# A change to a kernel

A Trainium2 kernel in raw Bass for eight cores. Each change is traced through the code before it is run; then its result is given, and at the end why.

## The inputs

From the reference program:

~~~python
D_MODEL = 2048
BATCH = 2
SEQ = 8192
DEPTH = 1
CHUNK = 64
D_MIX = D_MODEL
CONV_WIDTH = D_MIX // 2
CONV_HEADS = 8
CONV_HEAD_DIM = CONV_WIDTH // CONV_HEADS
CONV_K = 3
POOL_WIDTH = D_MIX - CONV_WIDTH
POOL_WINDOWS = (2, 4, 8, 16)
N_POOL_GROUPS = len(POOL_WINDOWS)
POOL_GROUP_DIM = POOL_WIDTH // N_POOL_GROUPS
IN_PROJ_WIDTH = 3 * CONV_WIDTH + POOL_WIDTH
D_FF = ((8 * D_MODEL // 3 + 255) // 256) * 256
EPS = 1e-6
kernel_name = "hybrid_shortconv_multiscale_pool_block"
def setup_inputs(seed: int = 0) -> dict:
    key = jax.random.key(seed)
    ks = jax.random.split(key, 16)
    L = DEPTH
    def nrm(k, shape, fan_in):
        return jax.random.normal(k, shape, jnp.float32) * (fan_in ** -0.5)
    def gain(k, shape):
        return 1.0 + 0.05 * jax.random.normal(k, shape, jnp.float32)
    return {
        "x": jax.random.normal(ks[0], (BATCH, SEQ, D_MODEL), jnp.float32),
        "ln_mix_pre": gain(ks[1], (L, D_MODEL)),
        "w_in": nrm(ks[2], (L, D_MODEL, IN_PROJ_WIDTH), D_MODEL),
        "conv_w": nrm(ks[3], (L, CONV_K, CONV_WIDTH), CONV_K),
        "pool_w": nrm(ks[4], (L, N_POOL_GROUPS, POOL_GROUP_DIM, POOL_GROUP_DIM), POOL_GROUP_DIM),
        "pool_scale": gain(ks[5], (L, POOL_WIDTH)),
        "w_out": nrm(ks[6], (L, D_MIX, D_MODEL), D_MIX),
        "ln_mix_post": gain(ks[7], (L, D_MODEL)),
        "ln_ffn_pre": gain(ks[8], (L, D_MODEL)),
        "w_gate": nrm(ks[9], (L, D_MODEL, D_FF), D_MODEL),
        "w_up": nrm(ks[10], (L, D_MODEL, D_FF), D_MODEL),
        "w_down": nrm(ks[11], (L, D_FF, D_MODEL), D_FF),
        "ln_ffn_post": gain(ks[12], (L, D_MODEL)),
    }
~~~

## The kernel

This version passes the check below. Parts that the changes do not touch are left out, as marked.

~~~python
import numpy as np
import concourse.bass as bass
import concourse.mybir as mybir
from concourse.bass_utils import run_bass_kernel_spmd
from contextlib import ExitStack
F32 = mybir.dt.float32
BF16 = mybir.dt.bfloat16
AF = mybir.ActivationFunctionType
ALU = mybir.AluOpType
N_CORES = 8
D = 2048
KC = 16
TT = 512
# ... lines 14 to 17 left out
FC = 44
EPS = 1e-6
NCONST = 160
C_G0, C_G1, C_G2, C_G3, C_CONV, C_PSC, C_INV = 0, 16, 32, 48, 64, 88, 96
STD_P = 3
class Count:
    def __init__(self, sem):
        self.sem, self.n, self.value = sem, 0, {}
    def tick(self, *events):
        self.n += 1
        for ev in events:
            self.value[ev] = self.n
        return 1
# ... lines 31 to 35 left out
    def at(self, *event):
        return self.value[event] if PASS["real"] else 1
# ... lines 38 to 41 left out
    def then_inc(self, sem, n):
        return self
class Queue:
    def __init__(self, engine):
        self.engine, self.past = engine, {}
    def wait_ge(self, sem, value):
        if self.engine is None or self.past.get(sem.name, 0) >= value:
            return
        self.past[sem.name] = value
        self.engine.wait_ge(sem, value)
    def matmul(self, out, **kw):
        return self.engine.matmul(out, **kw) if self.engine is not None else Nothing()
# ... lines 54 to 65 left out
class Ring:
    def __init__(self, slots):
        self.slots, self.turn, self.of, self.before, self.holder = list(slots), 0, {}, {}, {}
# ... lines 69 to 81 left out
        self.of[key], self.before[key] = s, self.holder.get(s)
        self.holder[s] = key
        return s
    def give(self, *key):
        self.kept.discard(self.of[key])
# ... lines 87 to 106 left out
    assert ns == KC
    return plan, list(range(ng, KC))
STD_PLAN, STD_REST = std_plan()
# ... lines 110 to 118 stand in the diff
N_CONV_GU = 24
STD_F = [list(range(STD_P)), list(range(STD_P - 1, -1, -1))]
HALVES = [[(f, e2) for f in STD_F[par] for e2 in range(2)] for par in range(2)]
# ... lines 122 to 137 left out
    slot, before, before_sums, before_isums, turn, holder = {}, {}, [], [], [0, 1, 2, 3, 4], {}
# ... lines 139 to 157 left out
def build_program():
# ... lines 159 to 161 left out
    consts_d = nc.dram_tensor("consts", [128, NCONST], F32, kind="ExternalInput").ap()
# ... lines 163 to 172 left out
    with ExitStack() as es:
        def sb(name, shape, dt):
            return es.enter_context(nc.sbuf_tensor(name, shape, dt))
        def count(name):
            return Count(es.enter_context(nc.semaphore(name)))
        XG = sb("XG", [128, 56, TT], BF16)
        F0 = sb("F0", [128, FC, TT], BF16)
        F1 = sb("F1", [128, FC, TT], BF16)
        units = [sb(f"unit{i}", [128, 4096], BF16) for i in range(5)]
        Tt = [sb(f"tt{i}", [128, TT], F32) for i in range(10)]
        consts = sb("constsb", [128, NCONST], F32)
        ones = sb("ones", [128, 128], BF16)
        carry_cu = sb("carry_cu", [128, 8, 2], F32)
        carry_v = sb("carry_v", [128, 8, 16], F32)
# ... lines 187 to 189 left out
        small = sb("small", [128, 64], F32)
        banks = [es.enter_context(nc.psum_tensor(f"bank{i}", [128, TT], F32)) for i in range(8)]
        mm, ac, dv = count("mm_done"), count("act_done"), count("vec_done")
# ... lines 193 to 196 left out
        y_out = [count(f"y_out{i}") for i in range(8)]
# ... lines 198 to 202 left out
        consts_in, poolw_in, halo_in = count("consts_in"), count("poolw_in"), count("halo_in")
        every = [mm, ac, dv, *unit_in, *x_in[0], *x_in[1], *x1_out[0], *x1_out[1], *x1_back, *y_out, *y_end, *chunk_in.values(), *next_in, *rs_io, *conv,
                 consts_in, poolw_in, halo_in]
        block = es.enter_context(nc.Block())
        bank_ring, sq_ring, sc_ring = Ring(range(8)), Ring(range(4)), Ring((4, 5))
        gt_ring = Ring((0, 1, 2, 3, 4, 5, 6, 9))
        rings = [bank_ring, sq_ring, sc_ring, gt_ring]
        def ps(*key):
            return banks[bank_ring.of[key]]
# ... lines 212 to 220 left out
        def f32v(ap):
            return ap.bitcast(F32).rearrange("p a b -> p (a b)")
# ... lines 223 to 228 left out
        def ffv(par, i):
            if par:
                lo = 2 * i if i < 4 else 2 * i + 4
# ... lines 232 to 235 left out
        def ffv2(par, n):
            if par == 0:
                t, lo = XG, 32 + 4 * n if n < 6 else 4 * n
            else:
                t, lo = F0, 4 * n if n < 2 else 4 * n + 4
            return t[:, lo:lo + 4, :].bitcast(F32).rearrange("p (k a) b -> p k (a b)", a=2)
        def xs(k, where=0):
            return f32v(F0[:, 12 + 2 * k:14 + 2 * k, :]) if where == 0 else f32v(XG[:, 16 + 2 * k:18 + 2 * k, :])
        def xs2(n, where=0):
            t = F0[:, 12 + 4 * n:16 + 4 * n, :] if where == 0 else XG[:, 16 + 4 * n:20 + 4 * n, :]
# ... lines 246 to 250 left out
        def nxb(i):
            return f32v((F0, F1)[i // 2][:, 40 + 2 * (i % 2):42 + 2 * (i % 2), :])
        def mov(i):
# ... lines 254 to 259 stand in the diff
        def ffa(par, f):
            return (F0, F1)[par][:, f, :]
        def unit(st):
# ... lines 263 to 269 left out
        def XB(lo):
            return XG[:, lo:lo + 8, :]
        IT1, IT2, IT3 = F0[:, 36:44, :], F1[:, 20:28, :], F0[:, 28:36, :]
        def IT4(lo, hi):
            if hi <= 4:
                return F1[:, 28 + lo:28 + hi, :]
            t = Tt[lo // 2 - 2][:].bitcast(BF16).rearrange("p (k n) -> p k n", n=TT)
            return t[:, lo % 2:lo % 2 + hi - lo, :]
# ... lines 278 to 280 left out
        def tensor_program(q):
            def bank(*key, keep=False):
                b = bank_ring.take(*key, keep=keep)
                old = bank_ring.before[key]
                if old is not None and ac.has("bank", *old):
                    q.wait_ge(ac.sem, ac.at("bank", *old))
                if old is not None and dv.has("bank", *old):
                    q.wait_ge(dv.sem, dv.at("bank", *old))
                return banks[b]
# ... lines 290 to 293 left out
            def first_norm(t):
                b = bank("x_stat", t, keep=True)
                for kc in range(KC):
                    src = ac if kc % 2 == 0 else dv
                    q.wait_ge(src.sem, src.at("x_sq", t, kc))
                    ones_mm(b[:], sqv("x_sq", t, kc), kc == 0, kc == KC - 1).then_inc(
                        mm.sem, mm.tick(("x_stat", t, kc), ("sq", "x_sq", t, kc)))
                bank_ring.give("x_stat", t)
            def in_stage(p):
# ... lines 303 to 309 left out
                def halos(s, keep=False):
# ... lines 311 to 317 left out
                    i.then_inc(mm.sem, mm.tick(("halo", s)))
                def M(s, part):
                    par, j = SEQ[s]
                    if p == 0 and s == 0:
# ... lines 322 to 324 left out
                        for two in (cols(s)[:2], cols(s)[2:]):
                            unit_ready(two[0][1])
                            for k in range(KC):
                                q.wait_ge(dv.sem, dv.at("xg", p, par, k))
                                for name, st, col in two:
                                    i = q.matmul(bs[name][:], lhsT=wv(st, k, col), rhs=xg(par, k), start=k == 0, stop=k == KC - 1)
                                    if k == KC - 1:
                                        i.then_inc(mm.sem, mm.tick(("in", p, s, name)))
                    else:
                        for name, st, col in cols(s)[2 * part:2 * part + 2]:
# ... lines 335 to 340 left out
                            if par == 1 and name == "B":
                                done += [("unit", "in", p, j, 0), ("unit", "in", p, j, 1)]
                            i.then_inc(mm.sem, mm.tick(*done))
# ... lines 344 to 353 stand in the diff
                    b = bank("in", p, s, name)
                    unit_ready(st)
                    for k in range(KC):
# ... lines 357 to 362 left out
                    i.then_inc(mm.sem, mm.tick(*done))
                def seven(s):
                    j = SEQ[s][1]
                    st, z = ("in", p, j, 0), j % 2
                    unit_ready(st)
                    if p == 0:
                        halos(s, keep=True)
                    a = bank("ia", p, j, keep=True)
                    product(a, quad(st, 0), xgk(0), True, ("iP1", p, j))
                    b = bank("ib", p, j)
# ... lines 373 to 375 left out
                    q.wait_ge(ac.sem, ac.at("is1", p, j))
# ... lines 377 to 380 left out
                    q.wait_ge(ac.sem, ac.at("is5", p, j))
                    q.wait_ge(dv.sem, dv.at("iS4", p, j))
                    product(b, quad(st, 0), xgk(24), False, ("iP3", p, j))
                    q.wait_ge(ac.sem, ac.at("ih2", p, j))
# ... lines 385 to 392 left out
                    if p == 0:
                        bank_ring.give("halo", s)
                for s in range(16):
                    if SEQ[s][1] >= J0:
                        if SEQ[s][0] == 0:
# ... lines 398 to 409 left out
                    M(s, 1)
            def head_stats(p, s):
                par, j = SEQ[s]
# ... lines 413 to 431 stand in the diff
                    ones_mm(b[:], sqv("yp_sq", p, s, e2), e2 == 0, e2 == 1).then_inc(
                        mm.sem, mm.tick(("pst", p, s, e2), ("sq", "yp_sq", p, s, e2)))
            def acc_stats(what, p, par):
                b = bank(what, p, par)
                q.wait_ge(dv.sem, dv.at("acc_out", what, p, par))
                ones_mm(b[:], sqv("acc_out", what, p, par), True, True).then_inc(
                    mm.sem, mm.tick((what, p, par), ("sq", "acc_out", what, p, par)))
            def chain_stat(p, par, i):
                b = bank("cst", p, par, keep=True) if i == 0 else ps("cst", p, par)
                q.wait_ge(ac.sem, ac.at("x1_sq", p, par, i))
                ones_mm(b[:], csq(i), i == 0, i == KC - 1).then_inc(mm.sem, mm.tick(("cst", p, par, i)))
                if i == KC - 1:
                    bank_ring.give("cst", p, par)
            def out_tile(p, par):
                def block(i, lo, hi):
                    st = ("out", p, par, i // 2)
                    b = bank("out", p, par, i) if lo == 0 else ps("out", p, par, i)
                    unit_ready(st)
                    w = unit(st)[:, :].rearrange("p (k n) -> p k n", n=256)
                    for k in range(lo, hi):
                        q.wait_ge(dv.sem, dv.at("mixed", p, par, k))
                        inst = q.matmul(b[:], lhsT=w[:, k, (i % 2) * 128:(i % 2 + 1) * 128], rhs=mixed(par, k),
                                        start=k == 0, stop=k == KC - 1)
# ... lines 455 to 470 stand in the diff
                    if par == 1 and 3 <= i < 11:
                        chain_stat(p, 0, 2 * (i - 3))
                        chain_stat(p, 0, 2 * (i - 3) + 1)
            def std_tile(p, par):
                m = 0
                for f in STD_F[par]:
                    for e2 in range(2):
                        for z in range(2):
                            st = std_unit(p, par, f, z)
                            b = bank("std", p, par, f, e2, z)
                            unit_ready(st)
                            for h in range(2):
                                for k in range(8 * h, 8 * h + 8):
                                    o = (2 * e2 + h) * 1024 + (k % 8) * 128
                                    q.wait_ge(dv.sem, dv.at("xf", p, par, k))
                                    i = q.matmul(b[:], lhsT=unit(st)[:, o:o + 128], rhs=xg(par, k), start=k == 0, stop=k == KC - 1)
                                if h == 1:
                                    i.then_inc(mm.sem, mm.tick(("std", p, par, f, e2, z), ("unit", *st)))
# ... lines 489 to 494 left out
            def product(b, lhs, rhs, first, *done):
# ... lines 496 to 498 left out
                i.then_inc(mm.sem, mm.tick(*done))
            def xgk(lo):
                return lambda k: XG[:, lo + k, :]
            def gu_fast(p):
                for n in range(NG + 1):
# ... lines 504 to 530 left out
                    if p == 0 and 2 <= n < 34:
# ... lines 532 to 534 left out
                        ones_mm(b[:], sqv("nx_sq", t, kc), kc == 0, kc == KC - 1).then_inc(
                            mm.sem, mm.tick(("nx_stat", t, kc), ("sq", "nx_sq", t, kc)))
                        if kc == KC - 1:
                            bank_ring.give("nx_stat", t)
            def dn_tile(p, par):
                for c in range(8):
                    bs = [bank("dn", p, par, 2 * c), bank("dn", p, par, 2 * c + 1)]
                    for ch in range(3):
# ... lines 543 to 546 left out
                        for e2 in range(2):
# ... lines 548 to 554 left out
                            i.then_inc(mm.sem, mm.tick(*done))
# ... lines 556 to 562 left out
            i.then_inc(mm.sem, mm.tick(("halo_stat",)))
# ... lines 564 to 574 left out
        def scalar_program(q):
            def act(func, out, in_, *done, scale=1.0, bias=0.0):
                if func == AF.Copy:
                    return q.activation(out=out, in_=in_, func=func).then_inc(ac.sem, ac.tick(*done))
                return q.activation(out=out, in_=in_, func=func, scale=scale, bias=bias).then_inc(ac.sem, ac.tick(*done))
            def rsqrt(bank_key, n, out, *done):
                cols = out.shape[1]
                act(AF.Ln, out, ps(*bank_key)[:, 0:cols], ("bank", *bank_key), scale=1.0 / n, bias=EPS)
                q.wait_ge(ac.sem, ac.n)
                act(AF.Exp, out, out, *done, scale=-0.5)
            def sq_take(*key, lo=0):
                sq_ring.take(*key, lo=lo)
                old = sq_ring.before[key]
                if old is not None:
                    src = mm if mm.has("sq", *old) else dv
                    q.wait_ge(src.sem, src.at("sq", *old))
                return sqv(*key)
# ... lines 592 to 603 left out
            def first_norm(t):
                for kc in range(KC):
                    if kc % 2 == 0:
                        out = sq_take("x_sq", t, kc)
                        q.wait_ge(x_in[0][kc // 2].sem, x_in[0][kc // 2].at("x", t, kc // 2))
                        act(AF.Square, out, xs(kc), ("x_sq", t, kc))
                    else:
                        sq_ring.take("x_sq", t, kc)
# ... lines 612 to 636 stand in the diff
                    cu = wide(0)
                    if j < J0:
                        q.wait_ge(mm.sem, mm.at("in", p, s, "C"))
# ... lines 640 to 653 stand in the diff
                            q.wait_ge(dv.sem, dv.at("pp", p, s - 1))
                        act(AF.Copy, small[:, 0:2], ps("halo", s)[:, 14:16], ("haloC", s))
                    else:
                        if s >= 1:
                            q.wait_ge(dv.sem, dv.at("pp", p, s - 1))
                        q.wait_ge(ac.sem, ac.at("carry_cu", t - 1, j))
                        act(AF.Copy, cu[:, 0:2], carry_cu[:, j, :], ("cu0", p, s))
                    if t < NTILE - 1:
                        q.wait_ge(dv.sem, dv.at("cu", p, s))
                        if t > 0:
                            q.wait_ge(ac.sem, ac.at("cu0", p, s))
                        act(AF.Copy, carry_cu[:, j, :], cu[:, TT:TT + 2], ("carry_cu", t, j))
# ... lines 666 to 680 stand in the diff
                        act(AF.Copy, vb[:, 0:16], carry_v[:, j, :], ("v0", p, s))
# ... lines 682 to 687 stand in the diff
                    if p == 0 and s == 1:
# ... lines 689 to 699 stand in the diff
                rsqrt((what, p, par), D, out[:], (what, p, par))
            def evac(what, p, par, i, out):
                key = (what, p, par, i)
                q.wait_ge(mm.sem, mm.at(*key))
                if i == 0:
                    act(AF.Square, Tt[2][:], ps(*key)[:], ("e_sq", *key))
                else:
                    sq = sq_take("e_sq", *key)
                    act(AF.Square, sq, ps(*key)[:], ("e_sq", *key))
                act(AF.Copy, out, ps(*key)[:], ("e", *key), ("bank", *key))
                if i == KC - 1:
                    sq_ring.take("acc_out", {"out": "rs1", "dn": "rs3"}[what], p, par)
            def evac_out(p, par, i):
                if par == 1:
                    q.wait_ge(dv.sem, dv.at("x1", p, 0, i))
                elif i < 2:
                    q.wait_ge(dv.sem, dv.at("y", p, 15))
                elif i < 4:
                    q.wait_ge(dv.sem, dv.at("mixed", p, 1, 7))
                else:
                    q.wait_ge(dv.sem, dv.at("mixed", p, 1, 15))
                    q.wait_ge(mm.sem, mm.at("yp", p, 15, 1))
# ... lines 722 to 725 left out
                evac("out", p, par, i, mov(i))
            def chain_sq(p, par, i):
# ... lines 728 to 730 left out
                act(AF.Square, csq(i), xs(i, par), ("x1_sq", p, par, i))
            def chain_rsqrt(p, par):
                q.wait_ge(mm.sem, mm.at("cst", p, par, KC - 1))
                rsqrt(("cst", p, par), D, Tt[1][:], ("rs2", p, par))
# ... lines 735 to 743 stand in the diff
                    if par == 1 and i == 10:
                        chain_rsqrt(p, 0)
                    if par == 1 and 1 <= i < 9:
# ... lines 747 to 751 left out
            def std_tile(p, par):
                def silu(n):
                    f, e2 = HALVES[par][n]
# ... lines 755 to 757 left out
                    elif par == 1:
                        q.wait_ge(dv.sem, dv.at("ff", p, 0, 4 + n))
                    q.wait_ge(mm.sem, mm.at("std", p, par, f, e2, 0))
                    act(AF.Silu, Tt[(4, 9)[n % 2]][:], ps("std", p, par, f, e2, 0)[:], ("silu", p, par, n),
# ... lines 762 to 850 left out
        def vector_program(q):
            def tt(out, in0, in1, op, *done):
                return q.tensor_tensor(out=out, in0=in0, in1=in1, op=op).then_inc(dv.sem, dv.tick(*done))
            def stt(out, in0, scalar, in1, op1, *done):
                return q.scalar_tensor_tensor(out=out, in0=in0, scalar=scalar, in1=in1, op0=ALU.mult, op1=op1).then_inc(
                    dv.sem, dv.tick(*done))
            def own():
                q.wait_ge(dv.sem, dv.n)
            def first_norm(t):
                for kc in range(1, KC, 2):
# ... lines 861 to 865 left out
                    tt(sqv("x_sq", t, kc), xs(kc), xs(kc), ALU.mult, ("x_sq", t, kc))
                q.wait_ge(ac.sem, ac.at("x_rs", t))
                for kc in range(KC):
                    stt(xg(t, kc), xs(kc), cst(C_G0 + kc), Tt[t][:], ALU.mult, ("xg", 0, t, kc))
            def heads(p, s):
                par, j = SEQ[s]
                q.wait_ge(ac.sem, ac.at("head", p, s))
                q.wait_ge(dv.sem, dv.at("y", p, s))
# ... lines 874 to 881 stand in the diff
                    if p == 1 and par == 1 and c < 8:
# ... lines 883 to 890 stand in the diff
                    if j < J0:
                        q.wait_ge(ac.sem, ac.at("C", p, s))
                        C, u = mov(0), ps("in", p, s, "u")
                    elif par == 0:
                        q.wait_ge(dv.sem, dv.at("ic11", p, j))
                        C, u = mov(0), ps("ia", p, j)
                    else:
                        q.wait_ge(dv.sem, dv.at("ic22", p, j))
                        C, u = Tt[6], Tt[9]
                    if j < J0 or par == 0:
                        q.wait_ge(mm.sem, mm.at("in", p, s, "u"))
                    if s >= 1 and 2 * p + SEQ[s - 1][0] < NTILE - 1:
                        q.wait_ge(ac.sem, ac.at("carry_cu", 2 * p + SEQ[s - 1][0], SEQ[s - 1][1]))
                    if s >= 1:
                        q.wait_ge(dv.sem, dv.at("pp", p, s - 1))
                    held = ("bank", "in", p, s, "u") if j < J0 else ("bank", "ia", p, j) if par == 0 else ("cu", p, s)
                    tt(cu[:, 2:2 + TT], C[:, :], u[:, :], ALU.mult, ("cu", p, s), held)
                    if t == 0:
                        q.wait_ge(ac.sem, ac.at("haloC", s))
                        tt(cu[:, 0:2], small[:, 0:2], ps("halo", s)[:, 30:32], ALU.mult, ("cu0", p, s), ("bank", "halo", s))
                    own()
                    q.tensor_scalar(out=pp, in0=cu[:, 2:2 + TT], scalar1=cst(C_CONV + 16 + j), scalar2=None, op0=ALU.mult).then_inc(
                        dv.sem, dv.tick(("pp0", p, s)))
                    if t > 0:
                        q.wait_ge(ac.sem, ac.at("cu0", p, s))
                    own()
# ... lines 917 to 925 stand in the diff
                    q.wait_ge(dv.sem, dv.at("pp", p, s))
# ... lines 927 to 959 stand in the diff
                    if j >= J0 + 2:
                        q.wait_ge(mm.sem, mm.at("iP6", p, j - 2))
                    tt(SQ(z, 0), quad(st, 2), quad(st, 3), ALU.add, ("iS1", p, j))
                    own()
                    tt(SQ(z, 1), SQ(z, 0), quad(st, 0), ALU.subtract, ("iS2", p, j))
                def fold(j):
                    st, z = ("in", p, j, 0), j % 2
                    q.wait_ge(mm.sem, mm.at("iP1", p, j))
                    q.wait_ge(dv.sem, dv.at("iS2", p, j))
# ... lines 969 to 974 stand in the diff
                                q.wait_ge(y_out[n].sem, y_out[n].at("y", 0, 1, n))
                        tt(IT3, XB(24), XB(16), ALU.subtract, ("iT3", p))
                    q.wait_ge(mm.sem, mm.at("iP2", p, j))
                    q.wait_ge(ac.sem, ac.at("is1", p, j))
                    tt(mov(0), ps("ic", p, j)[:], mov(0), ALU.add, ("ic11", p, j), ("bank", "ic", p, j))
                    q.wait_ge(mm.sem, mm.at("iP3", p, j))
                    q.wait_ge(ac.sem, ac.at("ih2", p, j))
                    tt(Tt[6][:], ps("ib", p, j)[:], Tt[6][:], ALU.add, ("ic12", p, j), ("bank", "ib", p, j))
                    q.wait_ge(mm.sem, mm.at("iP7", p, j))
                    q.wait_ge(ac.sem, ac.at("is5", p, j))
                    tt(Tt[9][:], ps("ia", p, j)[:], Tt[9][:], ALU.add, ("ic22", p, j))
                def operand_sums(s):
                    if s == J0:
# ... lines 988 to 990 left out
                        tt(IT1, XB(16), XB(0), ALU.subtract)
                        own()
                        tt(IT2, XB(24), IT1, ALU.subtract)
                    if s == J0 + 1:
                        own()
                        tt(IT4(0, 4), XG[:, 8:12, :], IT2[:, 0:4, :], ALU.subtract)
                        tt(IT4(4, 6), XG[:, 12:14, :], IT2[:, 4:6, :], ALU.subtract)
                        tt(IT4(6, 8), XG[:, 14:16, :], IT2[:, 6:8, :], ALU.subtract, ("iT", p))
                if BEFORE_ISUMS[p] is not None:
                    q.wait_ge(mm.sem, mm.at("unit", *BEFORE_ISUMS[p]))
                for s in range(16):
                    par, j = SEQ[s]
                    if p == 0 and s == 1:
                        first_norm(1)
# ... lines 1005 to 1018 stand in the diff
                        tail_scale(0, 1, 2 * TAIL_PAIRS[s] + 1)
            def acc_add(what, p, par, i):
# ... lines 1021 to 1026 left out
                if i < KC - 1:
                    tt(Tt[2][:], Tt[2][:], sqv("e_sq", *key), ALU.add, ("acc", *key), ("sq", "e_sq", *key))
                else:
# ... lines 1030 to 1033 left out
                    tt(sqv(*out), Tt[2][:], sqv("e_sq", *key), ALU.add, ("sq", "e_sq", *key), out)
            def chain_scale(p, par, i):
                stt(mov(i), mov(i), cst(C_G1 + i), Tt[0][:], ALU.mult, ("ms", p, par, i))
# ... lines 1037 to 1040 left out
            def chain_x1(p, par, i):
# ... lines 1042 to 1046 left out
                tt(xs(i, par), mov(i), xs(i, par), ALU.add, ("x1", p, par, i))
            def chain_xf(p, par, i):
# ... lines 1049 to 1052 left out
                if par == 1 and i >= 1:
                    q.wait_ge(dv.sem, dv.at("xf", p, 1, i // 2))
                stt(xg(par, i), xs(i, par), cst(C_G2 + i), Tt[1][:], ALU.mult, ("xf", p, par, i))
# ... lines 1056 to 1064 stand in the diff
                    if par == 1 and 1 <= i < 9:
                        chain_x1(p, 0, 2 * i - 2)
                        chain_x1(p, 0, 2 * i - 1)
# ... lines 1068 to 1073 left out
            def std_tile(p, par):
                def gated(n):
                    f, e2 = HALVES[par][n]
                    q.wait_ge(mm.sem, mm.at("std", p, par, f, e2, 1))
                    q.wait_ge(ac.sem, ac.at("silu", p, par, n))
                    tt(ffa(par, 2 * f + e2), ps("std", p, par, f, e2, 1)[:], Tt[(4, 9)[n % 2]][:], ALU.mult,
                       ("ff", p, par, 2 * f + e2), ("std_end", p, par), ("bank", "std", p, par, f, e2, 1))
                m = 0
                for n, (f, e2) in enumerate(HALVES[par]):
# ... lines 1083 to 1105 left out
            def gu_fast(p):
                silus = {}
                def sums_a(n):
                    st, z = ("gu", p, n), n % 2
                    q.wait_ge(unit_at(st).sem, unit_at(st).at(*st))
                    if n >= 2:
                        q.wait_ge(mm.sem, mm.at("P6", p, n - 2))
                    tt(SQ(z, 0), quad(st, 2), quad(st, 3), ALU.add, ("S1", p, n))
                    own()
                    tt(SQ(z, 1), SQ(z, 0), quad(st, 0), ALU.subtract, ("S2", p, n))
                    tt(quad(st, 2), quad(st, 0), quad(st, 2), ALU.subtract, ("S3", p, n))
# ... lines 1117 to 1197 left out
            q.memset(ones[:], 1.0).then_inc(dv.sem, dv.tick(("ones",)))
            q.wait_ge(consts_in.sem, consts_in.at("consts"))
# ... lines 1200 to 1219 left out
        def gpsimd_program(q):
            state = {"load": 0, "conv": 0}
            def load(st):
                size, s = 4096, SLOT[st]
                old = BEFORE[st]
                if old is not None and old[0] == "isums":
                    q.wait_ge(mm.sem, mm.at("iP6", old[1], 7))
# ... lines 1227 to 1271 left out
            def load_pw(p):
                if p == 1:
                    q.wait_ge(mm.sem, mm.at("dn", 0, 0, KC - 1))
                q.dma_start(out=poolw, in_=pool_w_v).then_inc(poolw_in.sem, poolw_in.landed(("poolw", p)))
# ... lines 1276 to 1281 left out
            def add_y(p, par, n):
                q.wait_ge(x1_out[par][n].sem, x1_out[par][n].at("x1", p, par, n))
                q.wait_ge(dv.sem, dv.at("fs", p, par, 2 * n + 1))
                q.dma_start(out=yT[2 * p + par][:, 2 * n:2 * n + 2, :], in_=ffv2(par, n), accum_op=ALU.add).then_inc(
                    y_out[n].sem, y_out[n].landed(("y", p, par, n)))
# ... lines 1287 to 1329 left out
        def sync_program(q):
# ... lines 1331 to 1344 left out
            def load_chunk(t, kc, i, *ev):
                q.dma_start(out=Tt[i][:], in_=xt[t][:, kc, :]).then_inc(chunk_in[i].sem, chunk_in[i].landed(ev))
            q.dma_start(out=consts[:], in_=consts_d).then_inc(consts_in.sem, consts_in.landed(("consts",)))
            q.dma_start(out=xhalo[:], in_=xhalo_d).then_inc(halo_in.sem, halo_in.landed(("halo",)))
            for n in range(8):
                load_x(0, n, 0, "x", 0, n)
            for n in range(8):
                q.wait_ge(dv.sem, dv.at("xg", 0, 0, 2 * n + 1))
# ... lines 1353 to 1367 stand in the diff
                q.wait_ge(mm.sem, mm.at("out", p, 0, KC - 1))
                for n in range(4, 8):
                    load_x(2 * p + 1, n, 1, "x", 2 * p + 1, n, "r")
# ... lines 1371 to 1374 left out
                if p == 0:
                    q.wait_ge(x1_out[0][7].sem, x1_out[0][7].at("x1", 0, 0, 7))
                    q.wait_ge(dv.sem, dv.at("xf", 0, 0, KC - 1))
                    for n in range(32):
                        if n >= 4:
                            q.wait_ge(ac.sem, ac.at("nx_sq", *divmod(n - 4, KC)))
                        if n == 21:
                            q.wait_ge(ac.sem, ac.at("nx_rs", 0))
                            q.dma_start(out=rsd[0], in_=Tt[7][:]).then_inc(rs_io[0].sem, rs_io[0].landed(("rs_out", 0)))
# ... lines 1384 to 1387 left out
                    q.dma_start(out=rsd[1], in_=Tt[7][:]).then_inc(rs_io[1].sem, rs_io[1].landed(("rs_out", 1)))
                    q.wait_ge(dv.sem, dv.at("ff", 0, 0, FC - 1))
                    for t in range(2):
                        q.wait_ge(rs_io[t].sem, rs_io[t].at("rs_out", t))
                        q.dma_start(out=Tt[t][:], in_=rsd[t]).then_inc(rs_io[t].sem, rs_io[t].landed(("rs_in", t)))
# ... lines 1393 to 1396 left out
                if p == 1:
                    q.wait_ge(mm.sem, mm.at("P4", 1, NG - 1))
                    for n in range(N_ACC, 8):
                        if n >= 6:
                            q.wait_ge(y_out[n].sem, y_out[n].at("y", 1, 0, n))
# ... lines 1402 to 1408 left out
            for n in range(8):
                q.wait_ge(y_out[n].sem, y_out[n].at("y", 1, int(n < N_ACC), n))
# ... lines 1411 to 1504 left out
~~~

## The check

Each version is built for the chip and then run in the instruction-level simulator with its race detector on. The run must end, and the outputs must be finite and agree with the reference within bounds. A version can fail by a data race, a semaphore race, a deadlock, NaN or inf, wrong values, a read of memory that it has not written, or a refusal by the build. The simulator fills memory that was never written with NaN and refuses most reads of bytes that still belong to an earlier tile.

## Change 1, to the kernel above

~~~diff
--- before.py
+++ after.py
@@ -110,9 +110,12 @@
 N_ACC = 3
 J0 = 2
 SEQ = [(par, j) for par in (0, 1) for j in range(J0)] + [(par, j) for j in range(J0, 8) for par in (0, 1)]
-TAIL_PAIRS = [6, 7, 0, 1, 2, 3, 4, 5]
+TAIL_PAIRS = [6, 7, 5, 0, 1, 2, 3, 4]
 STEP = {pj: s for s, pj in enumerate(SEQ)}
 POOLED = [s for s in range(16) if SEQ[s][1] % 2 == 1]
+YP_AT = {s: s + 2 if SEQ[s][1] >= J0 or SEQ[s][0] == 1 else s + 1 for s in POOLED}
+YP = {n: [s for s in POOLED if YP_AT[s] == n] for n in range(18)}
+PST = {n: [s for s in POOLED if YP_AT[s] + 1 == n] for n in range(18)}
 GROUPS = [(kind, f) for f in range(STD_P, 22) for kind in ("g", "u")]
 NG = len(GROUPS)
 CONV_OUT_AT = [3, 4, 5, 7, 8, 9, 11, 12]
@@ -254,6 +257,8 @@
             return f32v(F1[:, 2 * i:2 * i + 2, :])
         def wide(i):
             return f32v(F1[:, 32 + 3 * i:35 + 3 * i, :])[:, 0:528]
+        def vbuf(par, j):
+            return f32v(F0[:, 24:27, :])[:, 0:528] if par == 1 and j >= J0 else wide(1)
         def PL(i):
             return F1[:, 12 + i, :]
         poolw = F0[:, 8:12, :].rearrange("p a b -> p (a b)").rearrange("p (g k n) -> p g k n", g=4, k=2)
@@ -344,10 +349,12 @@
                     if p == 0 and par == 0 and part == 0:
                         halos(s)
                 def stats(s):
-                    if s >= 2:
-                        pool_stats(p, s - 2)
+                    for x in PST[s]:
+                        pool_stats(p, x)
                     if s >= 1:
                         head_stats(p, s - 1)
+                    for x in YP[s]:
+                        pool_mm(p, x)
                 def plain(s, col):
                     par, j = SEQ[s]
                     name, st, c = cols(s)[col]
@@ -413,19 +420,18 @@
                 b = bank("hst", p, s)
                 q.wait_ge(ac.sem, ac.at("y_sq", p, s))
                 ones_mm(b[:], sqv("y_sq", p, s), True, True).then_inc(mm.sem, mm.tick(("hst", p, s), ("sq", "y_sq", p, s)))
-                if j % 2 == 1:
-                    g = j // 2
-                    for e2 in range(2):
-                        b = bank("yp", p, s, e2)
-                        q.wait_ge(dv.sem, dv.at("pl", p, par, j))
-                        q.wait_ge(poolw_in.sem, poolw_in.at("poolw", p))
-                        for k in range(2):
-                            i = q.matmul(b[:], lhsT=poolw[:, g, k, e2 * 128:(e2 + 1) * 128], rhs=PL(4 * par + (2 * g + k) % 4),
-                                         start=k == 0, stop=k == 1)
-                        i.then_inc(mm.sem, mm.tick(("yp", p, s, e2)))
+            def pool_mm(p, s):
+                par, j = SEQ[s]
+                g = j // 2
+                for e2 in range(2):
+                    b = bank("yp", p, s, e2)
+                    q.wait_ge(dv.sem, dv.at("pl", p, par, j))
+                    q.wait_ge(poolw_in.sem, poolw_in.at("poolw", p))
+                    for k in range(2):
+                        i = q.matmul(b[:], lhsT=poolw[:, g, k, e2 * 128:(e2 + 1) * 128], rhs=PL(4 * par + (2 * g + k) % 4),
+                                     start=k == 0, stop=k == 1)
+                    i.then_inc(mm.sem, mm.tick(("yp", p, s, e2)))
             def pool_stats(p, s):
-                if SEQ[s][1] % 2 != 1:
-                    return
                 b = bank("pst", p, s)
                 for e2 in range(2):
                     q.wait_ge(ac.sem, ac.at("yp_sq", p, s, e2))
@@ -455,16 +461,20 @@
                     if hi == KC:
                         inst.then_inc(mm.sem, mm.tick(("out", p, par, i), ("unit", *st)))
                 if par == 0:
+                    block(0, 0, KC - 2)
+                    head_stats(p, 15)
+                    pool_mm(p, 14)
+                    block(1, 0, KC - 2)
+                    block(2, 0, KC - 2)
                     pool_stats(p, 14)
-                    block(0, 0, KC - 2)
-                    block(1, 0, KC - 2)
-                    head_stats(p, 15)
-                    block(0, KC - 2, KC)
-                    block(1, KC - 2, KC)
+                    block(3, 0, KC - 2)
+                    pool_mm(p, 15)
+                    for i in range(4):
+                        block(i, KC - 2, KC)
                 for i in range(KC):
-                    if par == 1 or i >= 2:
+                    if par == 1 or i >= 4:
                         block(i, 0, KC)
-                    if par == 0 and i == 2:
+                    if par == 0 and i == 4:
                         pool_stats(p, 15)
                     if par == 1 and i == 0:
                         acc_stats("rs1", p, 0)
@@ -612,25 +622,32 @@
                 q.wait_ge(mm.sem, mm.at("x_stat", t, KC - 1))
                 rsqrt(("x_stat", t), D, Tt[t][:], ("x_rs", t))
             def heads(p, s):
-                par, j = SEQ[s]
                 out = sc_take("head", p, s)
                 q.wait_ge(mm.sem, mm.at("hst", p, s))
                 rsqrt(("hst", p, s), 128, out[:], ("head", p, s))
-                if j % 2 == 1:
-                    for e2 in range(2):
-                        q.wait_ge(mm.sem, mm.at("yp", p, s, e2))
-                        if s > POOLED[0]:
-                            q.wait_ge(dv.sem, dv.at("pool", p, POOLED[POOLED.index(s) - 1], e2))
-                        act(AF.Copy, mov(4 + e2), ps("yp", p, s, e2)[:], ("yp", p, s, e2))
-                        out = sq_take("yp_sq", p, s, e2)
-                        act(AF.Square, out, ps("yp", p, s, e2)[:], ("yp_sq", p, s, e2), ("bank", "yp", p, s, e2))
+            def pool_evac(p, s):
+                for e2 in range(2):
+                    q.wait_ge(mm.sem, mm.at("yp", p, s, e2))
+                    if s > POOLED[0]:
+                        q.wait_ge(dv.sem, dv.at("pool", p, POOLED[POOLED.index(s) - 1], e2))
+                    act(AF.Copy, mov(4 + e2), ps("yp", p, s, e2)[:], ("yp", p, s, e2))
+                    out = sq_take("yp_sq", p, s, e2)
+                    act(AF.Square, out, ps("yp", p, s, e2)[:], ("yp_sq", p, s, e2), ("bank", "yp", p, s, e2))
             def pools(p, s):
-                if SEQ[s][1] % 2 != 1:
-                    return
                 out = sc_take("pool", p, s)
                 q.wait_ge(mm.sem, mm.at("pst", p, s, 1))
                 rsqrt(("pst", p, s), 256, out[:], ("pool_rs", p, s))
             def in_stage(p):
+                def folds(s):
+                    par, j = SEQ[s]
+                    if j >= J0 and par == 0:
+                        q.wait_ge(mm.sem, mm.at("iP1", p, j))
+                        q.wait_ge(dv.sem, dv.at("cu", p, s - 1))
+                        act(AF.Copy, mov(0), ps("ia", p, j)[:], ("is1", p, j))
+                        q.wait_ge(mm.sem, mm.at("iP5", p, j))
+                        act(AF.Copy, Tt[9][:], ps("ib", p, j)[:], ("is5", p, j))
+                        q.wait_ge(mm.sem, mm.at("iP6", p, j))
+                        act(AF.Copy, Tt[6][:], ps("ia", p, j)[:], ("ih2", p, j))
                 def E0(s):
                     par, j = SEQ[s]
                     t = 2 * p + par
@@ -640,14 +657,6 @@
                         if s >= 1:
                             q.wait_ge(dv.sem, dv.at("cu", p, s - 1))
                         act(AF.Copy, mov(0), ps("in", p, s, "C")[:], ("C", p, s), ("bank", "in", p, s, "C"))
-                    elif par == 0:
-                        q.wait_ge(mm.sem, mm.at("iP1", p, j))
-                        q.wait_ge(dv.sem, dv.at("cu", p, s - 1))
-                        act(AF.Copy, mov(0), ps("ia", p, j)[:], ("is1", p, j))
-                        q.wait_ge(mm.sem, mm.at("iP5", p, j))
-                        act(AF.Copy, Tt[9][:], ps("ib", p, j)[:], ("is5", p, j))
-                        q.wait_ge(mm.sem, mm.at("iP6", p, j))
-                        act(AF.Copy, Tt[6][:], ps("ia", p, j)[:], ("ih2", p, j))
                     if t == 0:
                         q.wait_ge(mm.sem, mm.at("halo", s))
                         if s >= 1:
@@ -666,15 +675,19 @@
                 def E1(s):
                     par, j = SEQ[s]
                     t = 2 * p + par
-                    vb = wide(1)
+                    vb = vbuf(par, j)
+                    if j > J0:
+                        q.wait_ge(dv.sem, dv.at("pl", p, par, j - 1))
+                    elif s >= 1:
+                        q.wait_ge(dv.sem, dv.at("pl", p, *SEQ[3 if s > 3 else s - 1]))
+                    if p == 1 and s == 2 * J0 + 1:
+                        q.wait_ge(y_out[5].sem, y_out[5].at("y", 0, 1, 5))
                     q.wait_ge(mm.sem, mm.at("in", p, s, "v"))
-                    if s >= 1:
-                        q.wait_ge(dv.sem, dv.at("pl", p, *SEQ[s - 1]))
                     act(AF.Copy, vb[:, 16:16 + TT], ps("in", p, s, "v")[:], ("v", p, s), ("bank", "in", p, s, "v"))
-                    out = sq_take("y_sq", p, s)
-                    q.wait_ge(dv.sem, dv.at("y", p, s))
-                    act(AF.Square, out, mov(2 + s % 2), ("y_sq", p, s))
+                    if j < J0:
+                        y_square(s)
                     if t == 0:
+                        q.wait_ge(dv.sem, dv.at("cu0", p, s))
                         act(AF.Copy, vb[:, 0:16], ps("halo", s)[:, 32:48], ("v0", p, s), ("bank", "halo", s))
                     else:
                         q.wait_ge(ac.sem, ac.at("carry_v", t - 1, j))
@@ -682,6 +695,12 @@
                     if t < NTILE - 1:
                         q.wait_ge(ac.sem, ac.at("v0", p, s))
                         act(AF.Copy, carry_v[:, j, :], vb[:, TT:TT + 16], ("carry_v", t, j))
+                    if j >= J0:
+                        y_square(s)
+                def y_square(s):
+                    out = sq_take("y_sq", p, s)
+                    q.wait_ge(dv.sem, dv.at("y", p, s))
+                    act(AF.Square, out, mov(2 + s % 2), ("y_sq", p, s))
                 if p == 1:
                     q.wait_ge(dv.sem, dv.at("xg", 1, 1, KC - 1))
                 for s in range(16):
@@ -689,11 +708,17 @@
                         first_norm(1)
                     if p == 1 and s == 0:
                         acc_rsqrt("rs3", 0, 1, Tt[3])
-                    E0(s)
-                    if s >= 2:
-                        pools(p, s - 2)
+                    folds(s)
+                    if SEQ[s][1] < J0 or SEQ[s][0] == 1:
+                        E0(s)
+                    for x in PST[s]:
+                        pools(p, x)
                     if s >= 1:
                         heads(p, s - 1)
+                    for x in YP[s]:
+                        pool_evac(p, x)
+                    if SEQ[s][1] >= J0 and SEQ[s][0] == 0:
+                        E0(s)
                     E1(s)
             def acc_rsqrt(what, p, par, out):
                 q.wait_ge(mm.sem, mm.at(what, p, par))
@@ -735,9 +760,11 @@
             def out_tile(p, par):
                 for i in range(KC):
                     if par == 0 and i == 0:
+                        heads(p, 15)
+                        pool_evac(p, 14)
                         pools(p, 14)
-                        heads(p, 15)
-                    if par == 0 and i == 2:
+                        pool_evac(p, 15)
+                    if par == 0 and i == 5:
                         pools(p, 15)
                     if par == 1 and i == 0:
                         acc_rsqrt("rs1", p, 0, Tt[0])
@@ -874,8 +901,6 @@
                 tt(mixed(par, j), mov(2 + s % 2), sc("head", p, s)[:], ALU.mult, ("mixed", p, par, j), ("sc", "head", p, s))
             def pools(p, s):
                 par, j = SEQ[s]
-                if j % 2 != 1:
-                    return
                 q.wait_ge(ac.sem, ac.at("pool_rs", p, s))
                 for e2 in range(2):
                     c = j - 1 + e2
@@ -883,8 +908,38 @@
                         q.wait_ge(y_out[c // 4].sem, y_out[c // 4].at("y", 0, 1, c // 4))
                     stt(mixed(par, 8 + c), mov(4 + e2), cst(C_PSC + c), sc("pool", p, s)[:], ALU.mult,
                         ("mixed", p, par, 8 + c), ("pool", p, s, e2), ("sc", "pool", p, s))
+            def window_sums(p, s):
+                par, j = SEQ[s]
+                t, g = 2 * p + par, j // 2
+                vb, sA, sB = vbuf(par, j), wide(2), wide(3)
+                q.wait_ge(ac.sem, ac.at("v0", p, s))
+                own()
+                tt(sA[:, 1:528], vb[:, 1:528], vb[:, 0:527], ALU.add)
+                cur = sA
+                if g >= 1:
+                    own()
+                    tt(sB[:, 3:528], sA[:, 3:528], sA[:, 1:526], ALU.add)
+                    cur = sB
+                if g >= 2:
+                    own()
+                    tt(sA[:, 7:528], sB[:, 7:528], sB[:, 3:524], ALU.add)
+                    cur = sA
+                if g >= 3:
+                    own()
+                    tt(sB[:, 15:528], sA[:, 15:528], sA[:, 7:520], ALU.add)
+                    cur = sB
+                if j >= 4:
+                    q.wait_ge(mm.sem, mm.at("yp", p, STEP[(par, (j - 4) | 1)], 1))
+                own()
+                pl = PL(4 * par + j % 4)
+                stt(pl, cur[:, 16:16 + TT], 1.0 / (2 << g), vb[:, 16:16 + TT], ALU.subtract, ("pl", p, par, j))
+                if t == 0:
+                    own()
+                    tt(small[:, 16:32], cur[:, 16:32], consts[:, C_INV + g * 16:C_INV + (g + 1) * 16], ALU.mult)
+                    own()
+                    tt(pl[:, 0:16], small[:, 16:32], vb[:, 16:32], ALU.subtract, ("pl", p, par, j))
             def in_stage(p):
-                cu, vb, sA, sB, pp = wide(0), wide(1), wide(2), wide(3), mov(1)
+                cu, pp = wide(0), mov(1)
                 def E0(s):
                     par, j = SEQ[s]
                     t = 2 * p + par
@@ -917,9 +972,7 @@
                     stt(pp, cu[:, 1:1 + TT], cst(C_CONV + 8 + j), pp, ALU.add)
                     own()
                     stt(pp, cu[:, 0:TT], cst(C_CONV + j), pp, ALU.add, ("pp", p, s))
-                def E1(s):
-                    par, j = SEQ[s]
-                    t, g = 2 * p + par, j // 2
+                def gate(s):
                     q.wait_ge(mm.sem, mm.at("in", p, s, "B"))
                     if s >= 2:
                         q.wait_ge(ac.sem, ac.at("y_sq", p, s - 2))
@@ -927,33 +980,8 @@
                     if s >= 2:
                         q.wait_ge(dv.sem, dv.at("mixed", p, *SEQ[s - 2]))
                     tt(mov(2 + s % 2), pp, ps("in", p, s, "B")[:], ALU.mult, ("y", p, s), ("bank", "in", p, s, "B"))
-                    q.wait_ge(ac.sem, ac.at("v0", p, s))
-                    if s >= 1:
-                        q.wait_ge(dv.sem, dv.at("pl", p, *SEQ[s - 1]))
-                    tt(sA[:, 1:528], vb[:, 1:528], vb[:, 0:527], ALU.add)
-                    cur = sA
-                    if g >= 1:
-                        own()
-                        tt(sB[:, 3:528], sA[:, 3:528], sA[:, 1:526], ALU.add)
-                        cur = sB
-                    if g >= 2:
-                        own()
-                        tt(sA[:, 7:528], sB[:, 7:528], sB[:, 3:524], ALU.add)
-                        cur = sA
-                    if g >= 3:
-                        own()
-                        tt(sB[:, 15:528], sA[:, 15:528], sA[:, 7:520], ALU.add)
-                        cur = sB
-                    if j >= 4:
-                        q.wait_ge(mm.sem, mm.at("yp", p, STEP[(par, (j - 4) | 1)], 1))
-                    own()
-                    pl = PL(4 * par + j % 4)
-                    stt(pl, cur[:, 16:16 + TT], 1.0 / (2 << g), vb[:, 16:16 + TT], ALU.subtract, ("pl", p, par, j))
-                    if t == 0:
-                        own()
-                        tt(small[:, 16:32], cur[:, 16:32], consts[:, C_INV + g * 16:C_INV + (g + 1) * 16], ALU.mult)
-                        own()
-                        tt(pl[:, 0:16], small[:, 16:32], vb[:, 16:32], ALU.subtract, ("pl", p, par, j))
+                    if SEQ[s][1] < J0:
+                        window_sums(p, s)
                 def sums_a(j):
                     st, z = ("in", p, j, 0), j % 2
                     q.wait_ge(unit_at(st).sem, unit_at(st).at(*st))
@@ -969,6 +997,8 @@
                     tt(quad(st, 2), quad(st, 0), quad(st, 2), ALU.subtract, ("iS3", p, j))
                     own()
                     tt(quad(st, 0), quad(st, 1), SQ(z, 1), ALU.subtract, ("iS4", p, j))
+                    if j > J0:
+                        window_sums(p, STEP[(1, j - 1)])
                     if j == J0:
                         if p == 1:
                             for n in (6, 7):
@@ -1005,14 +1035,21 @@
                     operand_sums(s)
                     if j >= J0 and par == 0:
                         fold(j)
-                    if s >= 2 * J0 - 1 and par == 1 and j < 7:
-                        sums_a(j + 1)
-                    E0(s)
-                    if s >= 2:
-                        pools(p, s - 2)
+                        if j < 7:
+                            sums_a(j + 1)
+                    if s == 2 * J0 - 1:
+                        sums_a(J0)
+                    if j < J0 or par == 1:
+                        E0(s)
+                    if j >= J0 and par == 1:
+                        window_sums(p, s - 1)
+                    for x in PST[s]:
+                        pools(p, x)
                     if s >= 1:
                         heads(p, s - 1)
-                    E1(s)
+                    if j >= J0 and par == 0:
+                        E0(s)
+                    gate(s)
                     if p == 1 and s < 8:
                         tail_start(0, 1)
                         tail_scale(0, 1, 2 * TAIL_PAIRS[s])
@@ -1056,9 +1093,10 @@
             def out_tile(p, par):
                 for i in range(KC):
                     if par == 0 and i == 0:
+                        window_sums(p, 15)
+                        heads(p, 15)
                         pools(p, 14)
-                        heads(p, 15)
-                    if par == 0 and i == 2:
+                    if par == 0 and i == 5:
                         pools(p, 15)
                     if par == 1 and i == 0:
                         chain_start(p, 0)
@@ -1353,15 +1391,15 @@
                 load_x(1, n, 0, "x", 1, n)
             for p in range(2):
                 if p == 0:
-                    for n in range(4):
+                    for n in range(3):
                         q.wait_ge(dv.sem, dv.at("xg", 0, 1, 2 * n + 1))
                         load_x(0, n, 0, "x", 0, n, "r")
                 else:
-                    for n in range(4):
+                    for n in range(3):
                         q.wait_ge(y_out[n + 2].sem, y_out[n + 2].at("y", 0, 1, n + 2))
                         load_x(2, n, 0, "x", 2, n, "r")
                 q.wait_ge(mm.sem, mm.at("in_done", p, 1))
-                for n in range(4, 8):
+                for n in range(3, 8):
                     load_x(2 * p, n, 0, "x", 2 * p, n, "r")
                 for n in range(4):
                     load_x(2 * p + 1, n, 1, "x", 2 * p + 1, n, "r")
~~~

### Trace

1. The diff, in order.
 - Constants: `TAIL_PAIRS` becomes [6,7,5,0,1,2,3,4]; `YP_AT`, `YP` and `PST` are new.
 - `vbuf`: for par 1, j >= 2 the v buffer becomes F0[24:27], otherwise `wide(1)`.
 - Tensor `stats`: pool statistics and pool matmuls follow the new tables.
 - Tensor `pool_mm` is split out of `head_stats`, with banks "yp" and PL slots.
 - Tensor `out_tile`: four partial blocks instead of two, with head/pool work between them.
 - Scalar: `pool_evac`, `folds`, a moved E0, new E1 waits, and `y_square` (bank, sq and sc rings).
 - Scalar `out_tile`: new order of heads, evacuations and pools.
 - Vector: `window_sums` split out of E1; `gate`; moved `sums_a` and E0.
 - Vector `out_tile`: begins with `window_sums(p, 15)`.
 - Sync: x reload n=3 (F0[24:28]) moves behind the `in_done` wait.

2. Tables. SEQ is s0=(0,0), s1=(0,1), s2=(1,0), s3=(1,1), s4=(0,2), s5=(1,2), ..., s14=(0,7), s15=(1,7). POOLED is 1,3,6,7,10,11,14,15. YP_AT gives 2,5,8,9,12,13,16,17; PST steps are 3,6,9,10,13,14,17,18. Steps 16 and above are handled in `out_tile`, which names 14 and 15 explicitly. Index 18 is never looked up.

3. First use of F0[24:27] in p=0: does the write at s=5 hit live x data? `xs(6)` and `xs(7)` are F0[24:28]. Vector `first_norm(1)` consumes them before step 1's gate. Scalar E1(5) waits `dv.at("pl", p, *SEQ[3 if s > 3 else s - 1])`, a later vector event at step 3. The old early reload of n=3 is gone. This closes.

4. First use in p=1. `ffv2(1, 5)` is F0[24:28], the source of `add_y(0, 1, 5)`. E1(5) waits `y_out[5].at("y", 0, 1, 5)`. Pair 5 is scaled at s=2 under the new `TAIL_PAIRS`, so the Vector part does not lie behind the wait. The order of `add_y` calls on the Pool queue is left out. The early reloads n=0..2 wait for y_out 2, 3 and 4, matching F0[12:24].

5. Middle trips of `vbuf`. At s=9 (1,4), E1 waits "pl"(1,3). That comes from `window_sums(STEP[(1, 3)])` = step 7, executed in `fold(4)` at s=8. Even steps use `wide(1)`: E1(8) waits "pl"(0,3), written by `window_sums(p, 6)` at s=7. Both producers precede their consumers, and `window_sums` waits for "v0" of its own step. sA/sB reuse is covered by `own()`.

6. Pool matmuls at middle trips. `pool_mm(6)` stands at 8 and `pool_mm(7)` at 9; their pl rows are produced at vector steps 7 and 8. `pool_evac(7)` at 9 waits for pool 6, whose statistics are issued in `PST[9]` first on Tensor, Scalar and Vector. PL reuse waits "yp" of (j-4)|1, for example s=1 at step 2. These close.

7. Last trip of the v buffer. Scalar E1(15) writes `vbuf(1, 7)` = F0[24:27] after waiting for `mm.at("in", p, 15, "v")`. Vector reads it in `out_tile`: `window_sums(p, 15)`, after `gate(15)`, which itself waits `mm.at("in", p, 15, "B")`. The sync queue now does:
`q.wait_ge(mm.sem, mm.at("in_done", p, 1))` then `for n in range(3, 8): load_x(2 * p, n, 0, ...)`.
For n=3, `xs2(3, 0)` is F0[24:28], the same bytes. What orders this DMA after the reads?

8. `in_done` is an mm event; its tick line is left out. By its name and its use before the IT1/IT3 overwrite it marks in-projection matmuls. No Tensor wait in the input stage can depend on `window_sums(p, 15)`. The first such wait is `pool_mm(p, 15)` on "pl" (1,7), in `out_tile`, and the printed ticks there carry no `in_done`. So a satisfied `in_done` says nothing about Vector's read, nor about Scalar's carry-column write `vb[:, 0:16]`. The body of `load_x` is also left out; the printed reloads place their own waits beforehand. No printed line orders the n=3 DMA after the last window sum. The Trainium skill states that engines synchronise only through semaphores, so the DMA write and these Scalar/Vector accesses are unordered. The loads n=4..7 do not share the problem: F0[28:44] holds matmul operands, which `in_done` does cover by its role.

9. Is the overlap real in time? After the last matmul Scalar still evacuates v, copies the carry and handles `y_square`; Vector then does gate 15 and five passes for g=3. The DMA needs only the matmul count. It can land during these, in p=0 and again in p=1. This is a data race.

10. Tensor `out_tile` banks. The takes for par 0 are out0, hst15, yp14a, yp14b, out1, out2, pst14, out3: eight. The ninth is yp15a in `pool_mm(p, 15)`. `bank("out", p, par, i)` has no keep. If the ring turns through eight slots, the ninth take gets out0's bank, and `bank` waits for `ac.at("bank", "out", p, 0, 0)`. That event comes from `evac`, after mm "out" 0, ticked in `block(0, KC - 2, KC)`, which stands behind `pool_mm(p, 15)`. Scalar meanwhile stands at `pool_evac(p, 15)`. That would be a cycle. The body of `Ring.take` is left out, so the cycle rests on plain rotation, which the `turn` field suggests.

11. Which comes first? The n=3 DMA is issued as the input stage ends. The suspected cycle needs four partial out blocks of 14 matmuls each, plus the pool-14 work, before Tensor reaches the ninth take. The matmuls of `pool_mm(15)` come after `window_sums(p, 15)` in any case for their data. The conflicting F0 accesses are therefore met earlier in a run, unless a build-time cycle search exists.

12. Remaining places. `small[:, 0:2]` and the halo bank: Scalar waits "cu0" before releasing the halo bank. `pool_evac(14)` waits for pool 11, produced at `PST[14]`. Blocks 0..3 over k=0..13 need no result of pools 14 (k=14,15). New operands are SBUF or single-PSUM-input forms already legal for their engines. No extra fault is found.

13. Ranking: the unordered x reload over F0[24:27] is met first and appears on every schedule the printed waits permit. The bank cycle in `out_tile` is a second fault, later in the run and tied to an unseen ring body. The forecast is a data race, with a deadlock as the alternative outcome.

Verdict before the run: it fails with a data race (chance of passing: 5 in 100).

### Result

The version failed with a data race.

~~~text
RaceCondition: Single-core race (core 0)
WRITE(F0) without proper synchronization with prior op READ(F0) which is Activation instruction #206, but this WRITE is only synchronized with Activation instructions through #199. The current op is SDMA packets on HWDGE queue of SP (qSPDynamicHW) engines 0,1,2,3,4,5,6,7,8,9,10,11,12,13,14,15 (#21 on engine 0).
Prior Instruction I-14023 : ACT Activation out=[dt.float32@carry_v_set+112:[[128, 128], [1, 16]]] in=[dt.float32@F0_set+6656:[[11264, 128], [1, 16]], 0, 1, 0] func=ActivationFunctionType.Copy  update:S[act_done]++1
Current Instruction I-79 :  SP DMACopy out=[dt.float32@F0_set+6144:[[11264, 128], [1, 1024]]] in=[dt.float32@xt_set+3072:[[8192, 128], [1, 1024]]] queue=qSPDynamicHW mode=Copy oob_is_err=True cce_op=AluOpType.bypass single_packet=False ant_dge_precooked=True  update:S[x0_in3]+=16
~~~

## Trying a fix

Steps 7 and 8 found it: SP's write I-79 at F0+6144 passes ACT's read I-14023 at F0+6656, synchronized only through #199. Both engines' last accesses need waits. Step 10's likely bank cycle needs kept banks; `pools(p, 15)` moves to i 4.

~~~diff
--- before.py
+++ after.py
@@ -452,5 +452,5 @@
                 def block(i, lo, hi):
                     st = ("out", p, par, i // 2)
-                    b = bank("out", p, par, i) if lo == 0 else ps("out", p, par, i)
+                    b = bank("out", p, par, i, keep=hi < KC) if lo == 0 else ps("out", p, par, i)
                     unit_ready(st)
                     w = unit(st)[:, :].rearrange("p (k n) -> p k n", n=256)
@@ -472,4 +472,5 @@
                     for i in range(4):
                         block(i, KC - 2, KC)
+                        bank_ring.give("out", p, par, i)
                 for i in range(KC):
                     if par == 1 or i >= 4:
@@ -765,5 +766,5 @@
                         pools(p, 14)
                         pool_evac(p, 15)
-                    if par == 0 and i == 5:
+                    if par == 0 and i == 4:
                         pools(p, 15)
                     if par == 1 and i == 0:
@@ -1097,5 +1098,5 @@
                         heads(p, 15)
                         pools(p, 14)
-                    if par == 0 and i == 5:
+                    if par == 0 and i == 4:
                         pools(p, 15)
                     if par == 1 and i == 0:
@@ -1400,4 +1401,6 @@
                         load_x(2, n, 0, "x", 2, n, "r")
                 q.wait_ge(mm.sem, mm.at("in_done", p, 1))
+                q.wait_ge(ac.sem, ac.at("y_sq", p, 15))
+                q.wait_ge(dv.sem, dv.at("pl", p, 1, 7))
                 for n in range(3, 8):
                     load_x(2 * p, n, 0, "x", 2 * p, n, "r")
~~~

The count for "y_sq" 15 follows the carry copy; "pl" (1,7) follows the last window read. Neither needs these reloads. With four output banks kept, pool 15 takes the banks of "hst" 15 and "yp" 14, already released without any output evacuation. Pools 15 at i 4 then precedes evacuation 4, and its statistics need only evacuation 1. The unseen ring body, loop tails and Pool queue order in the second pass remain risks; a pass is more likely than not. Chance of passing: 70 in 100.

The patched version passed the check.

The run confirms that the patched version, not run on a chip, has no race left that the check reports. The waits cure the fault but order more than needed: loads 4 to 7 wait too; placing n=3 last would spare them. Kept banks and `pools(p, 15)` at i 4 rest on guesses at `Ring.take` and the loop tail; the move gives up the change's i 5.

## Why change 1 failed

The rule is the Trainium skill's, from its overview of the architecture: engines run in parallel and are ordered only by semaphores. A Tensor count therefore says nothing of Scalar or Vector accesses that Tensor has not waited for. Before the change v sat in `wide(1)`, so the early n=3 load met no v reader. A chip is harmed if the DMA lands first: x data enters `carry_v` or the sums.

The trace in hindsight. The forecast was right. Step 8 decided it: `in_done` says nothing about later users of the v buffer. It names Vector's window sum and Scalar's `vb[:, 0:16]` write; the run met a neighbouring Scalar read, `vb[:, TT:TT + 16]`, from the same missing order. Step 9's order is loose, since `y_square` waits for the `y` that gate 15 ticks and so follows that gate. The failing run settles step 8 for Scalar in p=0; it says nothing of Vector's read and did not reach p=1. Step 8 rested on the left-out `in_done` tick and the left-out `load_x` body. Step 10's bank cycle rested on the left-out `Ring.take`: no run showed it, and it is likely real, since eight takes precede the first bank of `yp` 15. The patched version avoids it with `keep=hi < KC` and a `give`.

To carry over. When a change moves a buffer onto bytes that a later DMA reloads, list every engine's last access to those bytes and check that the DMA is ordered after each, by its own wait or through a chain of waits; a matmul count covers Scalar and Vector accesses only if Tensor waited for them before it.
